# A change to a kernel

A Trainium2 kernel in raw Bass. Each change is traced through the code before it is run; then its result is given, and at the end why.

## The inputs

From the reference program:

~~~python
D_MODEL = 1024
BATCH = 1
SEQ = 512
DEPTH = 2
POOL_GROUPS = 4
POOL_GROUP_DIM = 64
POOL_WINDOWS = (2, 4, 8, 16)
D_POOL = POOL_GROUPS * POOL_GROUP_DIM
D_CONV = 256
CONV_WIDTH = 31
N_HEADS = 8
N_KV_HEADS = 2
HEAD_DIM = 64
D_ATTN = N_HEADS * HEAD_DIM
D_KV = N_KV_HEADS * HEAD_DIM
IDX_HEADS = 8
IDX_DIM = 64
TOPK_MAX = 256
Q_BLOCK = 128
ROPE_THETA = 10000.0
N_BRANCH = 3
IN_SIZES = (D_POOL, 2 * D_CONV, D_ATTN, D_KV, D_KV, IDX_HEADS * IDX_DIM, IDX_DIM, IDX_HEADS, N_BRANCH * D_MODEL)
D_IN = sum(IN_SIZES)
D_FF = 2816
FFN_CONV_WIDTH = 3
LN_EPS = 1e-5
DEEPNORM_ALPHA = (2 * DEPTH) ** 0.25
DEEPNORM_BETA = (8 * DEPTH) ** -0.25
GRID_W = 64
CTX_LEN = 256
N_EVEN = (DEPTH + 1) // 2
N_ODD = DEPTH // 2
EPS = 1e-6
RWKV_HEAD = 64
RWKV_HEADS = (3 * D_MODEL // 4) // RWKV_HEAD
RWKV_W = RWKV_HEADS * RWKV_HEAD
LORA_W = 64
LORA_A = 64
FOUR_GROUPS = 4
FOUR_W = D_MODEL - RWKV_W
FOUR_GROUP_W = FOUR_W // FOUR_GROUPS
MIX_W = RWKV_W + FOUR_W
RWKV_GN_EPS = 64e-5
def setup_inputs(seed=0):
    out = dict(first_inputs(seed))
    for name, value in second_inputs(seed + 1).items():
        if name != "x":
            out[name + "_2"] = value
    return out
def setup_inputs(seed=0):
    import zlib
    import numpy as np
    out = dict(_drawn_inputs(seed))
    spreads = {}
    factors = {'b_in': 4.073,
     'conv_dw_b': 5.036,
     'conv_ln_g': 8.0,
     'conv_ln_b': 8.0,
     'ffn_dw_b': 4.527,
     'ev_w2_2': 5.599,
     'ev_lnx_b_2': 4.477}
    for name, (base, spread) in spreads.items():
        noise = np.random.default_rng([zlib.crc32(name.encode()), seed]).standard_normal(out[name].shape)
        drawn = base * np.exp(spread * noise) if base else spread * noise
        out[name] = __import__('jax').numpy.asarray(drawn.astype(out[name].dtype))
    for name, factor in factors.items():
        out[name] = (out[name] * factor).astype(out[name].dtype)
    return out
~~~

## The kernel

This version passes the check below. Parts that the changes do not touch are left out, as marked.

~~~python
import math
from contextlib import ExitStack, contextmanager
import numpy as np
import concourse.bass as bass
from concourse import mybir
F32 = mybir.dt.float32
F32R = mybir.dt.float32r
I32 = mybir.dt.int32
ALU = mybir.AluOpType
ACT = mybir.ActivationFunctionType
AX_X = mybir.AxisListType.X
P = 128
D = 1024
KD = D // P
L = 512
DEPTH = 2
POOL_WINDOWS = (2, 4, 8, 16)
POOL_TAIL = max(POOL_WINDOWS)
D_CONV = 256
TAPS = 31
HEADS, HEAD_DIM = 8, 64
# ... lines 22 to 27 left out
CTX = 256
T2 = CTX + L
GRID_W = 64
RW_HEADS = 12
RW_PAIRS = RW_HEADS // 2
RWKV_W = RW_HEADS * 64
N_SHIFT = 3 * RWKV_W + 256
CH = 64
NCH = T2 // CH
# ... lines 37 to 126 left out
    sems, held, turn = [], None, 0
# ... lines 128 to 131 left out
def stage(nc, names, ahead=None):
    ctx = ExitStack()
    Used.turn = 1 - Used.turn
    sems = []
    if ahead:
        sems += ahead.sems
        ctx.push(ahead.held)
    sems += [ctx.enter_context(nc.semaphore(f"{n}_{Used.turn}")) for n in names.split()]
    with nc.Block() as block:
        if Used.sems:
            @block.gpsimd
            def _(pool):
                clear(pool, Used.sems)
        yield block, sems
    if Used.held:
        Used.held.close()
    Used.sems, Used.held = sems, ctx
# ... lines 149 to 154 left out
    Used.sems, Used.held = [], None
# ... lines 156 to 181 left out
        last = nc.tensor.matmul(out[32 * j:32 * j + 32, :], mean_w[:, 0:32], x[:, n * j:n * j + n], start=start, stop=stop)
    return last
def to_all_rows(nc, banks, strips, pick):
    for j in range(4):
        ps = slice(32 * j, 32 * j + 32)
        last = nc.tensor.matmul(banks[:, j, 0:strips.shape[1]], pick[ps, :], strips[ps, :], start=True, stop=True)
# ... lines 188 to 190 left out
def four_banks(psum, first):
    return psum[:, 512 * first:512 * first + 2048].rearrange("p (j n) -> p j n", j=4)
class Deviation:
    NAMES = "dev_summed dev_safe dev_root dev_inverted dev_spread "
    COUNT = 5
# ... lines 196 to 215 left out
def norm_stats(nc, x, sq, room, psum, common, eps, ahead):
# ... lines 217 to 220 left out
    with stage(nc, "strips_ready strips_taken mean_ready centered squared hi_made " + Deviation.NAMES) as (block, sems):
# ... lines 222 to 257 left out
class NormEnd:
    NAMES = "norm_scaled norm_shifted norm_rounded norm_rested "
    COUNT = 4
# ... lines 261 to 290 left out
class Ring:
    def __init__(self, nc, ctx, name, landing, width, split=2):
        sb = lambda what, n, dt: ctx.enter_context(nc.sbuf_tensor(f"{name}_{what}", [P, n, width], dt))
# ... lines 294 to 306 left out
        self.sems = [self.held.enter_context(nc.semaphore(f"ahead{Ahead.turn}_landed{i}")) for i in range(ring.landing)]
# ... lines 308 to 319 left out
class Products:
    def __init__(self, nc, sems, ring, loads, groups, psum, regions, raw_tiles=(), both=(), ahead=None, pieces=1, need=None):
# ... lines 322 to 328 left out
        for i, parts in enumerate(loads):
# ... lines 330 to 332 left out
        self.last_of = {g[0]: i for i, g in enumerate(groups)}
        self.split_tiles = [t for t in range(len(loads)) if t not in raw_tiles]
        self.split_at = {t: i for i, t in enumerate(self.split_tiles)}
        self.whole = set(raw_tiles) | set(both)
        self.first = min(ring.split, len(self.split_tiles))
        self.sent, self.made = (n, ahead.split) if ahead else (0, 0)
        self.pieces = 1 if self.made else pieces
        self.finals = [i for i, x in enumerate(groups) if x[2]]
        self.region_at = [sum(x[2] is not None for x in groups[:i]) for i in range(len(groups))]
# ... lines 342 to 355 left out
    def load(self, sp, start=0, stop=None):
        n = self.ring.landing
        for i in range(max(start, self.sent), len(self.loads) if stop is None else stop):
# ... lines 359 to 388 left out
    def wait_lo(self, engine, i):
        if i < self.made:
            return
        if i < self.first:
            engine.wait_ge(self.first_lo_done, self.count(i))
        else:
            engine.wait_ge(self.lo_done, i - self.first + 1)
# ... lines 396 to 403 left out
    def split_first(self, dve):
        for i in range(self.made, self.first):
            self.make_lo(dve, self.nc.vector, i, self.first_lo_done)
    def split_lo(self, pool):
        for i in range(self.first, len(self.split_tiles)):
# ... lines 409 to 426 left out
        last = self.issue(pe, g, products, 0, raw, hi, lo, by_piece)
# ... lines 428 to 438 left out
        last = self.issue(pe, g, products[a:b], a, None, self.ring.hi[i], self.ring.lo[i], False)
        if part == parts - 1:
            last.then_inc(self.ready, 1)
    def issue(self, pe, g, products, first, raw, hi, lo, by_piece):
        for i, issue in enumerate(products, first):
# ... lines 444 to 449 left out
def block_of(at, k, n, left=0, width=None):
    def place(slot):
        view = slot[:, at:at + k * n].rearrange("p (k n) -> p k n", k=k)
        return view if width is None else view[:, :, left:left + width]
# ... lines 454 to 456 left out
class Modulation:
    NAMES = "rows_ready rows_taken mod_turned mod_taken "
    COUNT = 4
# ... lines 460 to 475 left out
    def make(self, pe, i):
# ... lines 477 to 480 left out
        for k in range(KD):
            strip = slice(32 * (k % STRIPS), 32 * (k % STRIPS) + 32)
# ... lines 483 to 501 left out
def ffn(nc, ring, loads, groups, n_up, thirds, psum, u, cv, hidden, h, col, kept_norm, next_norm, ahead, norm_of, next_tiles, mod_of, mod_after, silu, silu_dram):
    names = Products.names(ring, ahead) + NormEnd.NAMES + "step convolved activated multiplied rounded parted silu_landed "
    with stage(nc, names + Modulation.landing(1) + Modulation.NAMES, ahead) as (block, sems):
# ... lines 505 to 508 left out
        s.first = s.made + 1
        norm = norm_of(s.more[:NormEnd.COUNT])
        step, convolved, activated, multiplied, rounded, parted, silu_landed = s.more[NormEnd.COUNT:NormEnd.COUNT + 7]
        mod = mod_of(s.more[NormEnd.COUNT + 8:], s.more[NormEnd.COUNT + 7:NormEnd.COUNT + 8], 6, 7)
        mod_at = {g: i for i, g in enumerate(mod_after)}
# ... lines 514 to 607 left out
def between(nc, pool_in, pool_w, pw, pool_y, conv, o, sq, column, psum, common, col, parts, ahead):
    mean, mean_w = psum[:, 0:L], common["mean_conv"]
    pooled_at = lambda c: psum[:, (2 + c) * 512:(3 + c) * 512]
    names = ("pool_w_landed pooled pool_scaled mean_ready centered squared scaled silu_done "
             "o_rounded pool_rounded conv_rounded weights_hi " + Deviation.NAMES)
    V, S = nc.vector, nc.scalar
    rest = lambda c, x: V.tensor_tensor(parts[1][:, c, :], x, parts[0][:, c, :].bitcast(F32), ALU.subtract)
    with stage(nc, names) as (block, sems):
# ... lines 616 to 626 left out
        def _(pe):
# ... lines 628 to 631 left out
            for c in range(2):
                for half in range(2):
                    ps = slice(64 * half, 64 * half + 64)
                    last = nc.tensor.matmul(pooled_at(c)[ps, :], pool_w[ps, c, :], pool_in[ps, c, :], start=True, stop=True)
# ... lines 636 to 688 left out
def merge_and_out(nc, ring, loads, groups, n_merge, psum, gates, early, y3, merged, wo_parts, h, ahead, next_tiles):
    with stage(nc, Products.names(ring, ahead) + "step opened merged rounded rested", ahead) as (block, sems):
# ... lines 691 to 753 left out
def attention(nc, l, q, kd, qi, ki, v, wi, o, psum, common, ring, loads, groups, evacuate, ahead):
    ident = common["ident"]
    with ExitStack() as ctx:
        sb = lambda name, shape: ctx.enter_context(nc.sbuf_tensor(f"{name}{l}", shape, F32))
# ... lines 758 to 773 left out
        with stage(nc, Products.names(ring, ahead) + names, ahead) as (block, sems):
# ... lines 775 to 780 left out
            half_of = lambda h: slice(64 * (h % 2), 64 * (h % 2) + 64)
# ... lines 782 to 788 left out
            def _(pe):
                def scores(b, h):
                    n, ps = b * HEADS + h, half_of(h)
                    if n >= 2:
                        pe.wait_ge(scores_taken, n - 1)
                    nc.tensor.matmul(score_bank(n, (b + 1) * P), q[ps, h // 2, b * P:(b + 1) * P],
                                     kd[ps, h // 4, 0:(b + 1) * P], start=True, stop=True).then_inc(scores_ready, 1)
                def logits(b, i):
                    n, h = (b - 1) * HEADS + i, i ^ 1
                    ps = half_of(h)
                    if n >= 2:
                        pe.wait_ge(logits_taken, n - 1)
                    nc.tensor.matmul(logit_bank(n, (b + 1) * P), qi[ps, h // 2, b * P:(b + 1) * P],
                                     ki[ps, 0:(b + 1) * P], start=True, stop=True).then_inc(logits_ready, 1)
# ... lines 803 to 938 left out
def dense(nc, offset, n_k, moving, step=256, columns=None, start=True, stop=True):
    def product(k, i, which, part):
        def issue(raw, hi, lo, region):
            at = offset + k * step
            to = region[:, columns[0]:columns[1]] if columns else region
            return nc.tensor.matmul(to, (hi, lo)[which][:, at:at + P], moving(k)[part],
                                    start=start and k == 0 and i == 0, stop=stop and k == n_k - 1 and i == 2)
        return issue
    return [product(k, i, which, part) for k in range(n_k) for i, (which, part) in enumerate(((0, 0), (0, 1), (1, 0)))]
# ... lines 948 to 967 left out
def begin(nc, w, table, common, psum, h, norm_columns, mod, places, dram, ahead):
    V, S, PE = nc.vector, nc.scalar, nc.tensor
# ... lines 970 to 974 left out
    with ExitStack() as ctx:
        sb = lambda name, shape, dt=F32: ctx.enter_context(nc.sbuf_tensor("start_" + name, shape, dt))
# ... lines 977 to 990 left out
        with stage(nc, names + Deviation.NAMES + Modulation.landing(tiles) + Modulation.NAMES) as (block, sems):
# ... lines 992 to 1031 left out
            def _(pe):
                def turn_chunk(i, tokens, c):
                    if i >= 4:
                        pe.wait_ge(chunk_taken, i - 3)
                    for b in range(tokens.shape[1]):
                        last = PE.transpose(chunk_bank(i, L)[:, b * P:(b + 1) * P], tokens[:, b, c * P:(c + 1) * P], ident)
# ... lines 1038 to 1040 left out
                for i in range(2):
                    last = PE.transpose(psum[:, 3 * 512 + i * P:3 * 512 + (i + 1) * P], rows[:, i, :], ident)
# ... lines 1043 to 1069 left out
            def _(act):
# ... lines 1071 to 1077 left out
                for i, name in enumerate(("c", "c_ctx")):
                    S.activation(silu_c[:, :, i], columns[:, at[name]:at[name] + KD], ACT.Silu).then_inc(silu_ready, 1)
                for i, name in enumerate(("ln_in_g", "ln_in_b")):
# ... lines 1081 to 1151 left out
def first_block_layer(nc, ctx, l, w, h, gates, rstd, parts, common, psum, rope_dram, columns, last_norm, mod, mod_tiles, silu_dram, ring,
# ... lines 1153 to 1182 left out
    with ctx:
        sb = lambda name, shape: ctx.enter_context(nc.sbuf_tensor(f"{name}{l}", shape, F32))
# ... lines 1185 to 1194 left out
        with ExitStack() as inner:
# ... lines 1196 to 1210 left out
            def index_keys():
                def product(k, i, which, part):
                    return lambda raw, hi, lo, region: nc.tensor.matmul(
                        region[0:KI_WI, :], (hi, lo)[which][:, k * KI_WI:(k + 1) * KI_WI], moving(k)[part],
                        start=k == 0 and i == 0, stop=k == KD - 1 and i == 2)
                return [product(k, i, which, part) for k in range(KD) for i, (which, part) in enumerate(((0, 0), (0, 1), (1, 0)))]
            groups = [(g, index_keys() if kind == "ki" else dense(nc, 0, KD, moving, step=P), "act") for g, (kind, _) in enumerate(what)]
# ... lines 1218 to 1220 left out
            for g, (kind, i) in enumerate(what):
# ... lines 1222 to 1225 left out
            turns_of = lambda g: [n for n, turn in enumerate(turns) if turn[0] == g]
            done_at = {w_: g for g, w_ in enumerate(what)}
            keys_copied, index_copied = done_at["qi", 1], done_at["qi", 3]
            def evacuate(g, region):
                kind, i = what[g]
                if kind in home:
                    to = home[kind](i)
                    rows_ = slice(0, to.shape[0])
# ... lines 1234 to 1242 left out
            names = (Products.names(ring, tiles) + "rows_zeroed rows_landed rope_landed columns_turned columns_ready turned turn_taken "
                     "copies_landed step " + NormEnd.NAMES)
            with stage(nc, names, tiles) as (block, sems):
                s = Products(nc, sems, ring, loads, groups, psum, [(512 * b, 512) for b in ((0, 5, 1, 2, 3, 4) if l else range(6))], ahead=tiles)
                s.first = s.made + 1
# ... lines 1248 to 1310 left out
                def _(dve):
# ... lines 1312 to 1354 left out
                    for i in range(2):
                        dve.wait_ge(s.by_act, s.evacuated(done_at[("pool", i)], "act"))
                        a, b = sums[:, 0, :], sums[:, 1, :]
                        for half in range(2):
                            ps = slice(64 * half, 64 * half + 64)
                            src, shift, which = pool_in[ps, i, :], 1, 0
                            win = POOL_WINDOWS[2 * i + half]
                            while shift < win:
                                dst = sums[ps, which, :]
                                chain.then(nc.vector.tensor_tensor(dst[:, shift:], src[:, shift:], src[:, 0:L - shift], ALU.add))
                                chain.then(nc.vector.tensor_copy(dst[:, 0:shift], src[:, 0:shift]))
                                src, which, shift = dst, 1 - which, 2 * shift
                            cut = common["pool_cut"][ps, i * POOL_TAIL:(i + 1) * POOL_TAIL]
                            x = pool_in[ps, i, :]
                            other = sums[ps, which, 0:POOL_TAIL]
                            chain.then(nc.vector.tensor_tensor(other, src[:, 0:POOL_TAIL], cut, ALU.mult))
                            chain.then(nc.vector.scalar_tensor_tensor(x[:, POOL_TAIL:], src[:, POOL_TAIL:], 1.0 / win,
                                                                      x[:, POOL_TAIL:], ALU.mult, ALU.subtract))
                            chain.then(nc.vector.tensor_tensor(x[:, 0:POOL_TAIL], other, x[:, 0:POOL_TAIL], ALU.subtract))
# ... lines 1374 to 1384 left out
        with ExitStack() as inner:
# ... lines 1386 to 1393 left out
            loads = [[(block_of(P * at_, n, P), outs[j][:, :, P * m:P * m + P]) for j, (at_, n) in enumerate(merging)] for m in range(KD)]
# ... lines 1395 to 1407 left out
    with ExitStack() as inner:
# ... lines 1409 to 1420 left out
        groups += [(n_up + 3 * m + i, dense(nc, 0, b - a, of_third(a), step=P, start=a == 0, stop=b == KF), "dve" if b == KF else None)
                   for m in range(KD) for i, (a, b) in enumerate(thirds)]
# ... lines 1423 to 1430 left out
SPLIT = ((0, CTX), (CTX, T2))
LEVELS = (2, 4, 8, 16, 32)
def wide(psum, i):
    return psum[:, i * 1024 + 1024 - T2:(i + 1) * 1024]
def even_sums(nc, last_norm, mod, coef, room, sq, kept, kept_dram, h, xc, xc_dram, mus, stats, strips, at, psum, common, ahead):
# ... lines 1436 to 1438 left out
    n, m = L // 4, T2 // 4
    sums, mean = psum[:, 0:n], four_banks(psum, 1)[:, :, 0:n]
    means, roots, next_roots, spare = strips[:, 0:n], strips[:, n:2 * n], strips[:, 2 * n:2 * n + m], cols(strips, 2 * n + m)
    names = ("kept_landed context_landed strips_ready strips_taken mean_ready centered old_squared scaled squared context_squared hi_made biased "
             + Deviation.NAMES + Deviation.NAMES.replace("dev_", "next_"))
    with stage(nc, names) as (block, sems):
# ... lines 1445 to 1447 left out
        after = Deviation(nc, sems[17:], psum, 0, 4, common["strips"], next_roots, EPS2)
# ... lines 1449 to 1532 left out
def even_products(nc, w, u_dram, gates_dram, hn, gated, lora, w2, masks, parts, ring, loads, tables, raw, stats, mus, h, xc,
                  psum, common, coef, k_k, inv_norms, ahead):
    V, S, PE = nc.vector, nc.scalar, nc.tensor
# ... lines 1536 to 1538 left out
    spans = ((0, slice(CTX, T2), h), (1, slice(0, CTX), xc))
    groups = [(i, over_chunks(nc, 0, range(KD), parts, SPLIT, P), "act") for i in range(30)]
# ... lines 1541 to 1543 left out
    with stage(nc, Products.names(ring, ahead) + names, ahead) as (block, sems):
        s = Products(nc, sems, ring, loads, groups, psum, [(1024 * r + 1024 - T2, T2) for r in range(3)], ahead=ahead)
        s.first = s.made + 1
        (scaled, shifted, rounded, rest_dve, rest_pool, step, mixed, tables_landed, late_landed, by_channel, z_taken, by_token,
         gate_done, spilled, squared, norms_summed, norms_out, roots_out, *stored) = s.more
        norms = psum[:, 6 * 512:6 * 512 + T2 // 4]
# ... lines 1550 to 1555 left out
        def _(sp):
# ... lines 1557 to 1564 left out
            sp.dma_start(w2[:, 0, :], w["ev_w2_2"][0].rearrange("d k n -> (d k) n")).then_inc(late_landed, 16)
            sp.dma_start(w2[:, 1, :], w["ev_a2_2"][0].rearrange("d k n -> (d k) n")).then_inc(late_landed, 16)
# ... lines 1567 to 1575 left out
        def _(pe):
            first_two(pe, s, KD, 3, lambda c: pe.wait_ge(rest_pool if c % 2 else rest_dve, c // 2 + 1))
            for g in range(2, len(groups)):
                s.multiply(pe, g)
                for i in channel_items(g):
# ... lines 1581 to 1586 left out
                    PE.matmul(channel_bank(i), gated[:, 6 + j, t * P:(t + 1) * P], ch, start=True, stop=True).then_inc(by_channel, 1)
                if g in token_after:
# ... lines 1589 to 1592 left out
                    for table, t0, nt, a, b in ((ctx_table, 0, 2, 0, CTX), (seq_table, 2, 4, CTX, T2)):
                        for part in range(2):
                            for t in range(nt):
                                last = PE.matmul(token_out[:, a:b], z[:, j, t0 + t, part * P:(part + 1) * P], table[:, part, t, :],
# ... lines 1597 to 1606 left out
        def _(act):
# ... lines 1608 to 1618 left out
            for g in range(len(groups)):
# ... lines 1620 to 1646 left out
                if m == 20:
                    act.wait_ge(mixed, 20)
                    S.activation(lora[:, 0, :], lora[:, 0, :], ACT.Tanh)
# ... lines 1650 to 1658 left out
        def _(dve):
# ... lines 1660 to 1668 left out
            for m in range(20):
# ... lines 1670 to 1674 left out
                x, y = raw[:, m % 2, :], u[:, m % 4, :] if m < 18 else lora[:, m - 18, :]
# ... lines 1676 to 1681 left out
                for i, (dst, src, j) in enumerate(pairs):
# ... lines 1683 to 1697 left out
def even_layer(nc, w, h, last_norm, mod, xc, xc_dram, kept, kept_dram, common, psum, columns, at, coef):
    col = lambda name, i=0: cols(columns, at[name] + i)
    spill = lambda name, chunks, tokens=T2: nc.dram_tensor(name + "_spill", [P, chunks, tokens], F32, kind="Internal").ap()
    gates_dram, u_dram, o_dram = spill("gates", 8), spill("mixed", 18), spill("recurrence", RW_PAIRS)
    with ExitStack() as ctx:
        sb = lambda name, *shape: ctx.enter_context(nc.sbuf_tensor("second_" + name, [P, *shape], F32))
        m0, m1 = CONST_AT["upper"][0], CONST_AT["dft_ch"][0]
        masks, w2, lora, inv_norms = sb("masks", m1 - m0), sb("w2", 2, RWKV_W), sb("lora", 2, T2), sb("inv_norms", T2 // 4)
        with ExitStack() as inner:
            sbi = lambda name, *shape: inner.enter_context(nc.sbuf_tensor("second_" + name, [P, *shape], F32))
            hn, gated = sbi("mixed_in", KD, T2)[:, :, :], sbi("gated", 10, T2)[:, :, :]
            tables = sbi("dft_channels", 2 * P)[:, :], sbi("dft_seq", 2, 4, L)[:, :, :, :], sbi("dft_ctx", 2, 2, CTX)[:, :, :, :]
            parts = [inner.enter_context(nc.sbuf_tensor(n, [P, KD, T2], F32R))[:, :, :] for n in ("hn_hi", "hn_lo")]
            ring = Ring(nc, inner, "even", 3, KD * P)
            raw, mus = sbi("raw", 2, T2)[:, :, :], sbi("mus", 7, 20)[:, :, :]
# ... lines 1713 to 1717 left out
            even_products(nc, w, u_dram, gates_dram, hn, gated, lora[:, :, :], w2[:, :, :], masks[:, :], parts, ring, loads, tables, raw,
                          stats, mus, h, xc, psum, common, coef, lambda c: col("k_k", c), inv_norms[:, :], ahead)
        rwkv(nc, w, u_dram, o_dram, common, psum, col, at, columns, masks, w2, lora, inv_norms)
    return o_dram, gates_dram
def halves_matmul(nc, out, lhsT, rhs, start=True, stop=True, crossed=False):
    for hf in range(2):
        ps, to = slice(64 * hf, 64 * hf + 64), 1 - hf if crossed else hf
        last = nc.tensor.matmul(out[64 * to:64 * to + 64, :], lhsT[ps, :], rhs[ps, :], start=start, stop=stop)
# ... lines 1726 to 1729 left out
class Steps:
    NAMES = "p_ready p_taken u_ready u_taken s_ready state_ready state_scaled y_summed s_begun out_ready o_added "
    COUNT = 11
# ... lines 1733 to 1754 left out
        last = halves_matmul(nc, self.y_of(k), self.u_sb, b.mats[:, slot_of(self.i, n), CH:2 * CH], start=True, stop=False)
# ... lines 1756 to 1760 left out
        last = halves_matmul(self.nc, self.y_of(k), self.v(k), self.buf.ntrk[:, slot_of(self.i, self.order[k]), CH:],
                             start=False, stop=True, crossed=True)
# ... lines 1763 to 1825 left out
class Operands:
    def __init__(self, sb):
# ... lines 1828 to 1830 left out
        self.v_tok = sb("v_tok", 2, NCH, CH)
        self.put, self.st = sb("put", 3, CH), sb("st", 2, CH)
        self.o, self.decay = sb("o", 2, T2), sb("decay", 3, NCH)
SLOTS = 2 * NCH
GROUPS = NCH // 4
def slot_of(i, j):
    return (NCH * i + j) % SLOTS
def chunk_order(d):
    n = CTX // CH
    return list(range(NCH)) if d == 0 else list(range(n - 1, -1, -1)) + list(range(NCH - 1, n - 1, -1))
def rwkv(nc, w, u_dram, o_dram, common, psum, col, at, columns, masks, w2, lora, inv_norms):
    passes = 2 * RW_PAIRS
    with ExitStack() as ctx:
        sb = lambda name, *shape: ctx.enter_context(nc.sbuf_tensor("second_" + name, [P, *shape], F32))
        m0 = CONST_AT["upper"][0]
        mask = lambda name: masks[:, CONST_AT[name][0] - m0:sum(CONST_AT[name]) - m0]
        rkv = sb("rkv", 3, T2)
# ... lines 1848 to 1853 stand in the diff
        NORM_LOADS = 16 * (4 + 4 - SPLIT[1][0] // (T2 // 4) + 1)
        V, S, PE, G = nc.vector, nc.scalar, nc.tensor, nc.gpsimd
        by_chunk = lambda x: x.rearrange("p (n t) -> p n t", t=CH)
        r, k0, v = rkv[:, 0, :], rkv[:, 1, :], rkv[:, 2, :]
        triple = lambda p: u_dram[:, 0:18, :].rearrange("p (s c) t -> p s c t", s=3)[:, :, p, :]
        eye = mask("eye64")
# ... lines 1860 to 1865 stand in the diff
                     "rising exps_ready k_ready bonus_in bonus_ready step rkv_landed stored ")
            COUNT = 14
            PHASES = 12
            def __init__(self, sems, i, stores=None):
                (self.w_projected, self.a_projected, self.sg_ready, self.a_ready,
                 self.norm_ready, self.sums_ready, self.rising, self.exps_ready, self.k_ready,
                 self.bonus_in, self.bonus_ready, self.step, self.rkv_landed, self.stored) = sems
                self.p, self.d = divmod(i, 2)
                self.phases = self.PHASES if i < passes else 0
                self.region = wide(psum, 2)
                self.k = k_forward if self.d == 0 else sg
                self.loads = self.d == 0 and self.p < RW_PAIRS
                self.stores = stores
                ar, bk = buf.ar[:, i % 3, :, :], buf.bk[:, i % 2, :, :]
                self.a_op, self.r_op, self.b_op, self.k_op = ar[:, :, 0:CH], ar[:, :, CH:], bk[:, :, 0:CH], bk[:, :, CH:]
                self.decay = buf.decay[:, i % 3, :]
                self.n_sums = 1 if self.d == 0 else 2
            def load(self, sp):
                if self.loads:
                    sp.dma_start(rkv[:, :, :], triple(self.p)).then_inc(self.rkv_landed, 16)
                if self.stores is not None:
                    sp.dma_start(o_dram[:, self.stores, :], buf.o[:, self.stores % 2, :]).then_inc(self.stored, 16)
# ... lines 1888 to 1899 stand in the diff
                        pe.wait_ge(norms_landed, NORM_LOADS)
                    for j, (lo_, hi_) in enumerate(SPLIT):
                        ps = slice(32 * j, 32 * j + 32)
                        last = PE.matmul(self.region[:, lo_:hi_], pick_rows[ps, p * P:(p + 1) * P], norm_rows[ps, lo_:hi_], start=True, stop=True)
                    last.then_inc(self.norm_ready, 1)
                if phase == 5 and d == 1:
                    pe.wait_ge(self.a_ready, 1)
                    pe.wait_ge(self.bonus_in, 1)
                    project(self.region, common["head_sum"], cum[:, :]).then_inc(self.bonus_ready, 1)
            def act(self, act, phase):
                p, d = self.p, self.d
                if phase == 0:
                    act.wait_ge(self.w_projected, 1)
                    S.activation(sg[:, :], self.region, ACT.Sigmoid, bias=col("w0", 6 * d + p)).then_inc(self.sg_ready, 1)
                if phase == 1:
                    act.wait_ge(self.a_projected, 1)
                    S.activation(a[:, :], self.region, ACT.Sigmoid, bias=col("a0", 6 * d + p)).then_inc(self.a_ready, 1)
# ... lines 1917 to 1959 left out
                    V.tensor_tensor(o, self.region, v, ALU.mult)
                if phase == 9:
                    dve.wait_ge(self.exps_ready, 2)
                    V.scalar_tensor_tensor(self.a_op, by_chunk(kk[:, :]), -1.0, by_chunk(e2[:, :]), ALU.mult, ALU.mult)
                if phase == 10:
                    chain.then(V.tensor_tensor(a[:, :], kk[:, :], a[:, :], ALU.mult))
                if phase == 11:
                    V.tensor_tensor(self.b_op, by_chunk(a[:, :]), by_chunk(e3[:, :]), ALU.mult)
            def pool(self, pool, phase):
                if phase == 6:
                    if self.loads:
                        pool.wait_ge(self.rkv_landed, 16)
                    pool.wait_ge(self.exps_ready, 1)
                    G.tensor_tensor(self.r_op, by_chunk(r), by_chunk(e1[:, :]), ALU.mult)
                if phase == 8:
                    pool.wait_ge(self.k_ready, 1)
                    G.tensor_tensor(self.k_op, by_chunk(self.k[:, :]), by_chunk(e3[:, :]), ALU.mult)
# ... lines 1977 to 1984 stand in the diff
                    for j in range(4):
                        n = T2 // 4
                        sp.dma_start(norm_rows[0:32, n * j:n * j + n], inv_norms[32 * j:32 * j + 32, :]).then_inc(norms_landed, 16)
                    n = T2 // 4
# ... lines 1989 to 1995 stand in the diff
                        terms.pe(pe, phase, norms_landed)
                @block.scalar
                def _(act):
                    for phase in range(terms.phases):
                        terms.act(act, phase)
                @block.gpsimd
                def _(pool):
                    for phase in range(terms.phases):
                        terms.pool(pool, phase)
                @block.vector
                def _(dve):
                    chain = Chain(dve, terms.step)
                    chain.then(V.memset(reset[:, :], 1.0))
                    chain.then(V.memset(by_chunk(reset[:, :])[:, :, 0:1], 0.0))
                    chain.then(V.tensor_scalar(omka[:, :], columns[:, at["k_a"]:at["k_a"] + RW_PAIRS], -1.0, 1.0, ALU.mult, ALU.add))
                    for phase in range(terms.phases):
                        terms.dve(dve, phase, chain)
        def products(i):
# ... lines 2014 to 2023 left out
            slots = lambda g: slice(slot_of(i, starts[g]), slot_of(i, starts[g]) + 4)
            own = lambda g: slice(4 * g, 4 * g + 4)
# ... lines 2026 to 2034 left out
            with stage(nc, names + Terms.NAMES + Steps.NAMES) as (block, sems):
                (unit_ready, taken_act, taken_dve, wt_scaled, wt_begun, w_begun, masked, y_ready, y_taken, w_ready,
                 w_added, wt_turned) = sems[:12]
                terms = Terms(sems[12:12 + Terms.COUNT], i + 1, p - 1 if d == 1 and p else None)
                rec = Steps(nc, sems[12 + Terms.COUNT:], i - 1, buf, psum)
                slots_of_steps = len(units) + 2 * (len(rounds) + 1)
                @block.sync
                def _(sp):
                    terms.load(sp)
                @block.tensor
                def _(pe):
                    def beside(place):
                        for phase in terms.due(place, PLACES):
                            terms.pe(pe, phase)
# ... lines 2049 to 2051 left out
                    for n, (g, what) in enumerate(units):
# ... lines 2053 to 2055 left out
                        for c in range(4):
                            x, b_, k_ = starts[g] + c, slice(0, CH), slice(CH, 2 * CH)
# ... lines 2058 to 2100 left out
                def _(act):
                    def beside(place):
                        for phase in terms.due(place, PLACES):
                            terms.act(act, phase)
# ... lines 2105 to 2107 left out
                    for n, (g, what) in enumerate(units):
# ... lines 2109 to 2128 left out
                def _(dve):
                    chain = Chain(dve, terms.step)
                    def beside(place):
                        for phase in terms.due(place, PLACES):
                            terms.dve(dve, phase, chain)
# ... lines 2134 to 2139 left out
                    for n, (g, what) in enumerate(units):
# ... lines 2141 to 2151 left out
                    for n in range(len(rounds) + 1):
# ... lines 2153 to 2159 left out
                        if n:
                            level, g = rounds[n - 1]
                            dve.wait_ge(w_ready, n)
                            w_ = buf.wb[:, slots(g), CH:] if level < last_level else buf.wb[:, slots(g), 0:CH]
                            V.tensor_tensor(w_, w_, bank_w(n), ALU.add).then_inc(w_added, 1)
                        steps(len(units) + 2 * n + 1)
                @block.gpsimd
                def _(pool):
# ... lines 2168 to 2180 left out
                    for place in range(UNIT_PLACES):
                        for phase in terms.due(place, PLACES):
                            terms.pool(pool, phase)
                    for n in range(len(rounds) + 1):
                        if 2 <= n < len(rounds):
                            off_diagonal(n)
                        for phase in terms.due(UNIT_PLACES + n, PLACES):
                            terms.pool(pool, phase)
# ... lines 2189 to 2191 left out
        with stage(nc, "stored " + Steps.NAMES) as (block, sems):
# ... lines 2193 to 2210 left out
def over_chunks(nc, offset, order, parts, split, step):
    made = []
    for n, k in enumerate(order):
        for a, b in split:
            for i, (which, part) in enumerate(((0, 0), (0, 1), (1, 0))):
                def issue(raw, hi, lo, region, n=n, k=k, a=a, b=b, i=i, which=which, part=part):
                    at = offset + k * step
                    return nc.tensor.matmul(region[:, a:b], (hi, lo)[which][:, at:at + P], parts[part][:, k, a:b],
# ... lines 2219 to 2221 left out
class Tail:
    def __init__(self, nc, ctx):
# ... lines 2224 to 2226 left out
        self.q, self.k, self.v, self.g = view(q, RET_HEADS, L), view(k, RET_HEADS, T2), view(v, 6, D), view(g, RET_HEADS, L)
        self.by_768, self.k_room = view(v, KD, T2), self.room[:, k:k + QB * D]
        self.u = [self.room[:, q + T2 * c:q + T2 * (c + 1)] for c in range(5)] + [self.room[:, g + T2:g + 2 * T2]]
        self.rows = self.room[:, g + 2 * T2:g + 3 * T2]
        self.stats = self.room[:, g:g + T2]
        self.axial, self.rope_t, self.swapped = (view(g + T2 + 2 * L * i, 2, L) for i in range(3))
        self.strips = self.room[:, g + T2 + 6 * L:g + T2 + 6 * L + T2 // 4]
        self.spare = self.room[:, g + T2 + 6 * L + T2 // 4:g + T2 + 6 * L + T2 // 4 + 1]
def even_end(nc, w, tail, parts, ring, o_dram, h, xc, xc_dram, gates_dram, psum, common, col):
    V, S, PE = nc.vector, nc.scalar, nc.tensor
# ... lines 2237 to 2240 left out
    groups = [(m // 2, over_chunks(nc, m % 2 * P, order, parts, SPLIT, 256), "act") for m in range(KD)]
    names = ("fourier_landed gates_landed context_landed rows_landed mean_ready centered squared spread scaled gated_ready rounded "
             "rest " + " ".join(f"o_landed{c}" for c in range(RW_PAIRS)) + " " + Deviation.NAMES)
    with stage(nc, Products.names(ring) + names) as (block, sems):
        s = Products(nc, sems, ring, loads, groups, psum, [(1024 * r + 1024 - T2, T2) for r in (2, 3)])
        s.first = 2
# ... lines 2247 to 2267 left out
        def _(pe):
            def mean(c):
# ... lines 2270 to 2272 left out
                for a, b in SPLIT:
                    last = PE.matmul(wide(psum, c % 2)[:, a:b], common["head_mean"], u[c][:, a:b], start=True, stop=True)
# ... lines 2275 to 2287 left out
            def sum_of(m):
                pe.wait_ge(s.by_act, m + 1)
                return sum_in_strips(nc, psum[:, 0:T2 // 4], common["mean_d"], sq[:, m, :], m == 0, m == KD - 1)
# ... lines 2291 to 2362 left out
def residual_and_sums(nc, tail, h, xc, psum, common, coef, ahead):
    V, S, PE = nc.vector, nc.scalar, nc.tensor
    out, sq = tail.k, tail.by_768
    gains = coef[:, 0, 2, :, :]
    with stage(nc, "scaled updated squared hi_made " + Deviation.NAMES + " next_summed next_safe next_root next_inverted next_spread") as (block, sems):
        scaled, updated, squared, hi_made = sems[:4]
        dev = Deviation(nc, sems[4:9], psum, 0, 0, common["strips"], tail.strips, EPS2)
        after = Deviation(nc, sems[9:], psum, 4, 4, common["strips"], tail.strips, EPS2)
# ... lines 2371 to 2410 left out
def odd_products(nc, w, tail, parts, ring, loads, h, xc, psum, common, coef, ahead):
    V, S, PE = nc.vector, nc.scalar, nc.tensor
# ... lines 2413 to 2416 left out
    def by_token(t):
        def product(kc, i, which, part):
            return lambda raw, hi, lo, region: PE.matmul(
                region[:, 512:768], parts[part][:, kc, t * P:(t + 1) * P],
                (hi, lo)[which][:, kc * 256:(kc + 1) * 256], start=kc == 0 and i == 0, stop=kc == KD - 1 and i == 2)
        return [product(kc, i, which, part) for kc in range(KD)
                for i, (which, part) in enumerate(((0, 0), (0, 1), (1, 0)))]
    for i in range(16):
# ... lines 2425 to 2430 left out
        for m in range(2):
            split = SPLIT if kind == "k" else SPLIT[1:]
# ... lines 2433 to 2443 left out
    roped = [(g, q[:, i, :] if kind == "q" else k[:, i, CTX:]) for g, (kind, i, _) in enumerate(what) if kind in "qk"]
    rope_at = {g: n for n, (g, _) in enumerate(roped)}
    rope_of_all = len(groups) - KD - 1
    first_key = next(g for g, x in enumerate(what) if x[0] == "k")
    names = ("axial_landed scaled shifted rounded rest_dve rest_pool context_scaled context_shifted context_rounded context_rest "
             "swap_used rope_done step swapped0 swapped1")
    with stage(nc, Products.names(ring, ahead) + names, ahead) as (block, sems):
        regions = [(1024 * r + 1024 - T2, T2) for r in range(4)]
# ... lines 2452 to 2455 left out
        s.first = s.made
        (axial_landed, scaled, shifted, rounded, rest_dve, rest_pool, context_scaled, context_shifted, context_rounded, context_rest,
         swap_used, rope_done, step, *swapped) = s.more
        seq, ctx_ = slice(CTX, T2), slice(0, CTX)
# ... lines 2460 to 2537 left out
def retention(nc, w, tail, ring, rows, strips, psum, common, lg, ahead):
    V, S, PE = nc.vector, nc.scalar, nc.tensor
    q, k, v, y = tail.q, tail.k, tail.v, tail.g
    chunks, ident = T2 // P, common["ident"]
    with ExitStack() as ctx:
        sb = lambda name, *shape: ctx.enter_context(nc.sbuf_tensor("retention_" + name, [P, *shape], F32))
# ... lines 2544 to 2550 left out
        with stage(nc, names) as (block, sems):
# ... lines 2552 to 2557 left out
            turned = psum[:, 0:T2].rearrange("p (c n) -> p c n", c=chunks)
# ... lines 2559 to 2578 left out
            def _(pe):
                def turn(hd):
                    if hd:
                        pe.wait_ge(k_taken, hd)
                    for c in range(chunks):
                        last = PE.transpose(turned[:, c, :], k[:, hd, c * P:(c + 1) * P], ident)
                    last.then_inc(k_turned, 1)
                def states(hd):
# ... lines 2587 to 2590 left out
                    for c in (0, 1, 2, 5, 3, 4):
                        a, b = (0, 1) if c == 2 else (1, 2) if c == 5 else (0, 2)
                        last = PE.matmul(psum[:, sums_of[c]:sums_of[c] + P * (b - a)], k_tokens[:, hd % 2, c, :],
# ... lines 2594 to 2596 left out
                def score(hd):
                    if hd:
                        pe.wait_ge(weighted, hd)
                    for b in range(QB):
                        ps = slice(b * P, (b + 1) * P)
                        last = PE.matmul(scores[:, ps], k[:, hd, CTX + b * P:CTX + (b + 1) * P], q[:, hd, ps], start=True, stop=True)
                    last.then_inc(scores_ready, 1)
                def outputs(hd):
# ... lines 2605 to 2609 left out
                    for b in range(QB):
                        ps = slice(b * P, (b + 1) * P)
                        PE.matmul(result[:, ps], v[:, 2 + b, hd * P:(hd + 1) * P], weighed[:, hd % 2, ps], start=True, stop=False)
                        for side in range(2):
                            last = PE.matmul(result[:, ps], state[:, hd % 2, b, side, :], q_scaled[:, hd % 2, side, ps], start=False, stop=side == 1)
# ... lines 2615 to 2633 left out
            def _(act):
# ... lines 2635 to 2639 left out
                def scale_values(hd):
                    for side in range(2):
                        to, of = v_scaled[:, hd % 2, :, side, :], v[:, :, hd * P:(hd + 1) * P]
                        near = slice(1, 5) if side == 0 else slice(2, 6)
# ... lines 2644 to 2732 left out
def end_of_all(nc, w, out, tail, ring, rows, strips, parts, loads, h, psum, common, coef, ahead):
    V, S, PE = nc.vector, nc.scalar, nc.tensor
# ... lines 2735 to 2738 left out
    after_names = Deviation.NAMES.replace("dev_", "after_")
    gain = coef[:, 1, 2, 0, :]
    with stage(nc, Products.names(ring, ahead) + names + Deviation.NAMES + after_names, ahead) as (block, sems):
        s = Products(nc, sems, ring, loads, groups, psum, [(512 * b, L) for b in (4, 5, 7)], ahead=ahead)
        s.first = s.made + 1
        spread, scaled, rounded, rest_dve, rest_pool, normed, updated, updated_pool, turned, taken, stored = s.more[:11]
        dev = Deviation(nc, s.more[11:16], psum, 6, 0, common["strips"], strips[:, 0, :], EPS2)
        after = Deviation(nc, s.more[16:], psum, 6, 0, common["strips"], strips[:, 1, :], EPS2)
# ... lines 2747 to 2766 left out
        def _(pe):
# ... lines 2768 to 2788 left out
            for c in range(KD):
# ... lines 2790 to 2792 left out
                for b in range(QB):
                    last = PE.transpose(by_token(c)[:, b * P:(b + 1) * P], h[:, c, b * P:(b + 1) * P], common["ident"])
# ... lines 2795 to 2834 left out
def second_block(nc, w, out, h, last_norm, mod, common, psum, kept_dram, xc_dram):
    with ExitStack() as ctx:
        sb = lambda name, shape: ctx.enter_context(nc.sbuf_tensor("second_" + name, shape, F32))
# ... lines 2838 to 2843 left out
        with ExitStack() as inner:
            parts = [inner.enter_context(nc.sbuf_tensor(n, [P, KD, T2], F32R))[:, :, :] for n in ("tail_hi", "tail_lo")]
# ... lines 2846 to 2863 left out
def program(nc, w, out):
    with ExitStack() as ctx:
        sb = lambda name, shape, dt=F32: ctx.enter_context(nc.sbuf_tensor(name, shape, dt))
# ... lines 2867 to 2905 left out
~~~

## The check

Each version is built for the chip and then run in the instruction-level simulator with its race detector on. The run must end, and the outputs must be finite and agree with the reference within bounds. A version can fail by a data race, a semaphore race, a deadlock, NaN or inf, wrong values, a read of memory that it has not written, or a refusal by the build. The simulator fills memory that was never written with NaN and refuses most reads of bytes that still belong to an earlier tile.

## Change 1, to the kernel above

~~~diff
--- before.py
+++ after.py
@@ -1848,6 +1848,7 @@
         reset, sg, cum, a, kk, e1, e2, e3, tmp = (sb(n, T2) for n in "reset sg cum a kk e1 e2 e3 tmp".split())
         k_forward = sb("k_forward", T2)
         norm_rows, pick_rows = sb("norm_rows", T2), sb("pick_rows", RW_PAIRS * P)
+        w2_other, lora_other = sb("w2_other", 2, RWKV_W), sb("lora_other", 2, T2)
         buf = Operands(sb)
         y, off = sb("y", NCH, CH), sb("off", 2, 4, CH)
         omka = sb("omka", RW_PAIRS)
@@ -1860,6 +1861,12 @@
         def project(region, lhsT, rhs):
             for lo_, hi_ in SPLIT:
                 last = PE.matmul(region[:, lo_:hi_], lhsT, rhs[:, lo_:hi_], start=True, stop=True)
+            return last
+        def project_lora(region, which, p, d, first):
+            ds_, other = slice(64 * d, 64 * d + 64), slice(64 - 64 * d, 128 - 64 * d)
+            for n, (lo_, hi_) in enumerate(SPLIT):
+                ps, w_, x_ = (other, w2_other, lora_other) if n and not first else (ds_, w2, lora)
+                last = PE.matmul(region[:, lo_:hi_], w_[ps, which, p * P:(p + 1) * P], x_[ps, which, lo_:hi_], start=True, stop=True)
             return last
         class Terms:
             NAMES = ("w_projected a_projected sg_ready a_ready norm_ready sums_ready "
@@ -1888,12 +1895,11 @@
                     sp.wait_ge(self.stored, 16)
             def pe(self, pe, phase, norms_landed=None):
                 p, d = self.p, self.d
-                ds_ = slice(64 * d, 64 * d + 64)
                 if phase == 0:
-                    project(self.region, w2[ds_, 0, p * P:(p + 1) * P], lora[ds_, 0, :]).then_inc(self.w_projected, 1)
+                    project_lora(self.region, 0, p, d, norms_landed is not None).then_inc(self.w_projected, 1)
                 if phase == 1:
                     pe.wait_ge(self.sg_ready, 1)
-                    project(self.region, w2[ds_, 1, p * P:(p + 1) * P], lora[ds_, 1, :]).then_inc(self.a_projected, 1)
+                    project_lora(self.region, 1, p, d, norms_landed is not None).then_inc(self.a_projected, 1)
                 if phase == 3 and d == 0:
                     pe.wait_ge(self.a_ready, 1)
                     if norms_landed is not None:
@@ -1977,8 +1983,8 @@
             def due(self, place, places):
                 return range(self.phases * place // places, self.phases * (place + 1) // places)
         def first_terms():
-            with stage(nc, Terms.NAMES + "norms_landed") as (block, sems):
-                terms, norms_landed = Terms(sems[:Terms.COUNT], 0), sems[Terms.COUNT]
+            with stage(nc, Terms.NAMES + "norms_landed copied") as (block, sems):
+                terms, (norms_landed, copied) = Terms(sems[:Terms.COUNT], 0), sems[Terms.COUNT:]
                 @block.sync
                 def _(sp):
                     terms.load(sp)
@@ -1989,7 +1995,12 @@
                     for j in range(SPLIT[1][0] // n, 4):
                         sp.dma_start(norm_rows[32:64, n * j:n * j + n], inv_norms[32 * j:32 * j + 32, :]).then_inc(norms_landed, 16)
                     sp.dma_start(pick_rows[:, :], w["head_rows"][:, 0:RW_PAIRS * P]).then_inc(norms_landed, 16)
+                    for d in range(2):
+                        ps, other = slice(64 * d, 64 * d + 64), slice(64 - 64 * d, 128 - 64 * d)
+                        sp.dma_start(w2_other[other, :, :], w2[ps, :, :]).then_inc(copied, 16)
+                        sp.dma_start(lora_other[other, :, :], lora[ps, :, :]).then_inc(copied, 16)
                     sp.wait_ge(norms_landed, NORM_LOADS)
+                    sp.wait_ge(copied, 64)
                 @block.tensor
                 def _(pe):
                     for phase in range(terms.phases):
~~~

### Trace

1. The diff, hunk by hunk.
- Hunk 1 adds SBUF tensors `w2_other` [128, 2, 768] and `lora_other` [128, 2, 768], fp32.
- Hunk 2 adds `project_lora`, which chooses partitions and source tensors for each entry of `SPLIT`.
- Hunk 3 drops `ds_` from `Terms.pe`. Phases 0 and 1 call `project_lora` on `self.region`, with `first = norms_landed is not None`.
- Hunk 4 adds the semaphore `copied` to the `first_terms` stage and changes the unpacking.
- Hunk 5 adds four SBUF-to-SBUF DMAs on sync, each adding 16 to `copied`, and a wait for 64.

2. Does the growth fit? Each new tensor takes 2 x 768 x 4 = 6144 bytes per partition, 12288 together.
   The full total cannot be formed, since `Operands` is partly left out. A comparison inside `even_layer` is possible, because `inner` closes before `rwkv` is called.
   `inner` holds `hn` 24576, `gated` 30720, the tables 1024 + 16384 + 4096, `parts` 49152 and `raw` 6144. It also holds `mus` 560 and a ring of at least 3 x 4096 landing bytes plus its split buffers.
   That is about 145 KB without the split buffers, and about 161 KB if hi and lo hold two slots each.
   The printed part of `rwkv` is `rkv` 9216, nine T2 rows 27648, and `k_forward`, `norm_rows` and `pick_rows` 9216. `y` and `off` add 5120.
   The visible uses of `buf` suggest at least about 80 KB: `ar` 18432, `bk` 12288, three arrays of 24 slots with at least 12288 each, `v_tok` 6144, `o` 6144 and small ones.
   With the new 12288 this comes to at least some 144 KB, apparently below the earlier peak of the same outer context. The sizes in `Operands` are an estimate, so a small doubt about space stays.

3. Do the names and the unpacking hold? `Terms.NAMES` lists 14 names and ends in a space, so `Terms.NAMES + "norms_landed copied"` splits into 16.
   `sems[:14]` goes to `Terms`, and `sems[14:]` has two entries for `(norms_landed, copied)`. The count fits.
   `ds_` was used only in the two replaced lines of `pe`; printed phases 3 and 5 do not name it.

4. Are the copies placed as they are read? For d = 0, `ps` = 0:64 and `other` = 64:128, so `w2_other[64:128] = w2[0:64]` and `lora_other[64:128] = lora[0:64]`. For d = 1, rows 64:128 go to 0:64.
   `project_lora` with d = 0 reads `other` = 64:128 of both copies, which hold the d = 0 weights and activations. With d = 1 it reads 0:64, which hold those of d = 1.
   `w2` is loaded by `"d k n -> (d k) n"`, so direction d really lies in rows 64d to 64d + 63. The products stay the same sums over the same 64 values.

5. Which matmuls run with which operands? In `first_terms`, `terms.pe(pe, phase, norms_landed)` makes `first` true, so both splits read `w2` and `lora` and no copy is touched while it is landing.
   In `products(i)`, `terms.pe(pe, phase)` makes `first` false. At i = 0 the next terms have index 1, so p = 0 and d = 1. Split 0 reads rows 64:128 of the originals, and split 1 reads rows 0:64 of the copies.
   A middle trip, i = 5, makes index 6: p = 3, d = 0, weight columns 384 to 511. At i = 10 the index is 11: p = 5, d = 1, columns 640 to 767, the last of `RWKV_W` = 768.
   At i = 11 the index is 12 = `passes`, so `phases` is 0 and no matmul is issued.

6. Is each copy complete before its first read? Four DMAs give 4 x 16 = 64, and `sp.wait_ge(copied, 64)` asks for the full total.
   The Trainium skill's DMA page says an intermediate value proves nothing when DMAs share a semaphore; here the only wait is for the sum of all four, so every engine share must have landed.
   The readers sit in the next `stage`, a later `nc.Block`. The sync program must pass its wait before its block ends. The next stage's `clear(pool, Used.sems)` of the old semaphores likewise depends on that block boundary separating the engines.
   The body of the block exit is not printed, but the kernel's stages rest on it throughout; `k_forward` and `kk` cross stages in the same way.

7. Are the sources stable while the DMAs read them? `w2` was loaded under `late_landed`, and `lora` was rewritten by `S.activation(lora[:, 0, :], ..., ACT.Tanh)` in `even_products`, both in an earlier stage.
   The wait on `late_landed` is among left-out lines. In `first_terms`, phase 0 on PE has no wait of its own before reading `w2`, so the data must be complete there already.
   No printed line of `rwkv` writes `w2` or `lora`, and PE reads beside DMA reads do not conflict.

8. Does tiling bring a PSUM fault? `self.region` is `wide(psum, 2)`, psum columns 2304 to 3071. Split 0 covers 2304 to 2559, in bank 4, and split 1 covers 2560 to 3071, which is all of bank 5.
   The new feature is that adjacent matmuls use row halves 0:64 and 64:128, which may run at once. The Trainium skill's PSUM page forbids two row tiles in one bank × quadrant at once; here the banks differ.
   What about a neighbour in bank 5? Phase 1 follows `pe.wait_ge(self.sg_ready, 1)`, reached only after the phase 0 projection has completed and been read. Phase 3 waits for `a_ready`. Phase 0 is the first user in its stage.
   Bank 4 keeps the row half it had before, so anything hidden in its first 256 columns meets no new row tile.

9. Does one increment on the last matmul cover both? `project_lora` returns split 1's matmul, and `.then_inc(self.w_projected, 1)` hangs on it.
   The TensorE page states that matmuls start and end in program order even across row tiles, and calls an increment on the last one sound. `act` waits for 1 and then reads both banks.
   Both matmuls use `start=True, stop=True` in separate banks, so neither clears bits that the other needs.

10. Are the operands legal? Each stationary and moving slice has 64 rows from partition 0 or 64, both sides equal, fp32 and at most 512 output columns. The output starts at partition 0.
    The DMAs move 64 partitions of 6144 contiguous bytes, SBUF to SBUF, with partitions in dim 0. That is allowed on sync with no cast.

11. Weighing: no fault was followed to an end. The riskiest new access is PE's read of `w2_other` and `lora_other` in the first `products` stage; `sp.wait_ge(copied, 64)` with the block end closes it.
    What remains is SBUF space, whose sum is partly hidden, and second to that the unprinted block exit. The forecast is that this version will pass.

Verdict before the run: it passes the check (chance of passing: 88 in 100).

### Result

The version passed the check. It also gave the right result on a Trainium2 chip.

## Why change 1 passed

A near version failed with a semaphore race:

~~~text
SemaphoreRace: PE (I-17502) waits for semaphore $135 norms_landed_1 >= 128, which can be met by SP (I-17480) (incremented it to 16), SP (I-17481) (incremented it to 32), SP (I-17482) (incremented it to 48), SP (I-17483) (incremented it to 64), SP (I-17484) (incremented it to 80), SP (I-17485) (incremented it to 96), SP (I-17486) (incremented it to 112), SP (I-17487) (incremented it to 128) and also by SP (I-17484) (incremented it to 80), SP (I-17485) (incremented it to 96), SP (I-17486) (incremented it to 112), SP (I-17487) (incremented it to 128), SP (I-17488) (incremented it to 144), SP (I-17489) (incremented it to 160), SP (I-17490) (incremented it to 176), SP (I-17491) (incremented it to [cut]
~~~

From that version to this one:

~~~diff
--- before.py
+++ after.py
@@ -1984,6 +1984,6 @@
                 return range(self.phases * place // places, self.phases * (place + 1) // places)
         def first_terms():
-            with stage(nc, Terms.NAMES + "norms_landed") as (block, sems):
-                terms, norms_landed = Terms(sems[:Terms.COUNT], 0), sems[Terms.COUNT]
+            with stage(nc, Terms.NAMES + "norms_landed copied") as (block, sems):
+                terms, (norms_landed, copied) = Terms(sems[:Terms.COUNT], 0), sems[Terms.COUNT:]
                 @block.sync
                 def _(sp):
@@ -1998,7 +1998,8 @@
                     for d in range(2):
                         ps, other = slice(64 * d, 64 * d + 64), slice(64 - 64 * d, 128 - 64 * d)
-                        sp.dma_start(w2_other[other, :, :], w2[ps, :, :]).then_inc(norms_landed, 16)
-                        sp.dma_start(lora_other[other, :, :], lora[ps, :, :]).then_inc(norms_landed, 16)
-                    sp.wait_ge(norms_landed, NORM_LOADS + 64)
+                        sp.dma_start(w2_other[other, :, :], w2[ps, :, :]).then_inc(copied, 16)
+                        sp.dma_start(lora_other[other, :, :], lora[ps, :, :]).then_inc(copied, 16)
+                    sp.wait_ge(norms_landed, NORM_LOADS)
+                    sp.wait_ge(copied, 64)
                 @block.tensor
                 def _(pe):
~~~

The easiest place to break was the count on `norms_landed`. PE waits there in phase 3: `pe.wait_ge(norms_landed, NORM_LOADS)`. With `SPLIT[1][0] // (T2 // 4)` = 256 // 192 = 1, `NORM_LOADS` is 16 × 8 = 128. Exactly eight DMAs increment it: four for rows 0:32, three for rows 32:64, one for `pick_rows`. So 128 means that all of them have landed.

The near version sent the four copies to `norms_landed` too. Twelve DMAs then gave 192, and any eight could meet 128. The message shows this: PE (I-17502) can be released by I-17480 to I-17487, or by a set that starts at I-17484 and reaches I-17491. I-17488 to I-17491 are likely the four copies. In the second set I-17480 to I-17483, likely the rows 0:32 loads, need not have landed when PE reads `norm_rows`.

Here `.then_inc(copied, 16)` and `sp.wait_ge(copied, 64)` keep the counts apart; 64 is the whole of four copies. The rule is in the message and in the Trainium skill's DMA page: a wait below the total of unordered DMAs in flight on one semaphore does not tell which landed.

The trace in hindsight. Step 6 decided the forecast: `copied` counts four DMAs and its only wait asks for all 64. It stopped short of the real risk, though: it never counted the eight increments of `norms_landed` against PE's wait for 128, which the separate semaphore leaves exact. Step 2 rested on guessed shapes in `Operands`; the result settles that the space suffices. Steps 6 and 7 leaned on the unprinted block exit and the hidden `late_landed` wait, and step 8's "Phase 0 is the first user in its stage" on left-out PE lines. The checker's pass and the right chip result found no fault there, without showing those lines.

To carry over. When a change adds DMAs to a stage, list every wait on the semaphore that they increment, on all engines. A wait for less than the new total can be met by the wrong DMAs, unless the added ones are ordered after that wait or after the DMAs that it counts. Where they are not, give the added ones their own semaphore and wait for its full count.
